# Four-layer encoder trunk: gated feed-forward halves around three kinds of token mixer

A Trainium2 kernel in Tile, and a series of changes to it. Each change is traced through the code, then its result is given.

The kernel keeps the residual `xr` in SBUF and, for each of four layers, adds the outputs of a feed-forward half, a mixer (`mixer_a`, `mixer_b` or `mixer_c`) and a second feed-forward half. Each fp32 operand of the weight products is split into a high part and a rest, and three TensorE products accumulate in PSUM. `Stream` hands out weight pieces: DMA fills `raw`, ScalarE writes `hi`, VectorE writes `lo` (from the second piece on kept as `pending` until `settle`), and eight slots bound how far it runs ahead. TensorE, VectorE and ScalarE follow program order under `tc.manual_schedule`, while Tile supplies the waits between engines and the slot releases. Large activations share single-slot tags such as `h0`, `h1`, `l0`, `l1` and `yg`, so each new owner takes over the bytes of an earlier one.

## The inputs

The reference program's inputs, by name, type and shape:

~~~text
x: float32 [1, 256, 1024]
norm_g: float32 [4, 6, 1024]
ff1_w_in: float32 [4, 1024, 5632]
ff1_w_out: float32 [4, 2816, 1024]
ff2_w_in: float32 [4, 1024, 5632]
ff2_w_out: float32 [4, 2816, 1024]
a_w_qkv: float32 [2, 1024, 3072]
a_rel_bias: float32 [2, 16, 257]
a_w_o: float32 [2, 1024, 1024]
b_w_in: float32 [1, 1024, 2048]
b_ln_g: float32 [1, 1024]
b_ln_b: float32 [1, 1024]
b_w_s: float32 [1, 8, 128, 128]
b_b_s: float32 [1, 8, 128]
b_w_o: float32 [1, 1024, 1024]
c_w_qkv: float32 [1, 1024, 3072]
c_lambda: float32 [1, 4, 64]
c_subln_g: float32 [1, 128]
c_w_o: float32 [1, 1024, 1024]
~~~

## The kernel

This version passes the check below.

~~~python
import math
from contextlib import ExitStack
import concourse.bass as bass
import concourse.tile as tile
from concourse import mybir
from concourse._compat import with_exitstack
from concourse.masks import make_identity
F32 = mybir.dt.float32
BF16 = mybir.dt.bfloat16
F32R = mybir.dt.float32r
AF = mybir.ActivationFunctionType
ALU = mybir.AluOpType
AX = mybir.AxisListType
P = 128
D = 1024
S = 256
DEPTH = 4
KD = D // P
DFF = 2816
NJ = DFF // P
EPS = 1e-6
CHUNK = 64
HA = 16
HC = 8
LAMBDA_LAYER = 2
LAMBDA_INIT = 0.8 - 0.6 * math.exp(-0.3 * LAMBDA_LAYER)
WC = 2048
PIECE = 1024
SLOTS = 8
MASKED = -1e30
FAR = 1e32
@with_exitstack
def encoder_trunk_kernel(
    ctx: ExitStack,
    tc: tile.TileContext,
    x_t: bass.AP,
    gains: bass.AP,
    w: bass.AP,
    a_bias: bass.AP,
    b_ln_g: bass.AP,
    b_ln_b: bass.AP,
    b_ws: bass.AP,
    b_bs: bass.AP,
    c_lambda: bass.AP,
    c_subln: bass.AP,
    out: bass.AP,
):
    nc = tc.nc
    const = ctx.enter_context(tc.tile_pool(name="const", bufs=1))
    wpool = ctx.enter_context(tc.tile_pool(name="wpool", bufs=3))
    act = ctx.enter_context(tc.tile_pool(name="act", bufs=1))
    tmp = ctx.enter_context(tc.tile_pool(name="tmp", bufs=2))
    small = ctx.enter_context(tc.tile_pool(name="small", bufs=2))
    pp = ctx.enter_context(tc.tile_pool(name="pp", bufs=3, space=bass.MemoryType.PSUM))
    pst = ctx.enter_context(tc.tile_pool(name="pst", bufs=2, space=bass.MemoryType.PSUM))
    ctx.enter_context(
        tc.manual_schedule(engines={mybir.EngineType.PE, mybir.EngineType.DVE, mybir.EngineType.Activation})
    )
    class Stream:
        def __init__(self):
            self.pieces = {}
            self.raws = []
            self.now = 0
            self.split_next = 0
            self.allowed = SLOTS
            self.held = True
            self.pending = None
        def load(self):
            c = len(self.raws)
            raw = wpool.tile([P, WC], F32, tag="raw", name="w_raw")
            self.raws.append(raw)
            if c > 0:
                nc.sync.dma_start(raw, w[c])
        def split(self):
            i = self.split_next
            self.split_next += 1
            while len(self.raws) <= i // 2:
                self.load()
            raw = self.raws[i // 2][:, (i % 2) * PIECE:(i % 2 + 1) * PIECE]
            hi = wpool.tile([P, PIECE], F32R, tag="hi", name="w_hi", bufs=SLOTS)
            lo = wpool.tile([P, PIECE], F32R, tag="lo", name="w_lo", bufs=SLOTS)
            if i == 0:
                for a in range(0, PIECE, PIECE // 2):
                    self.high(raw, hi, slice(a, a + PIECE // 2))
                    self.low(raw, hi, lo, slice(a, a + PIECE // 2))
            else:
                self.high(raw, hi, slice(0, PIECE))
                self.settle()
                self.pending = (raw, hi, lo, slice(0, PIECE))
            if i % 2 == 1:
                self.raws[i // 2] = None
            self.pieces[i] = (hi, lo)
        def high(self, raw, hi, cols):
            nc.scalar.copy(hi[:, cols], raw[:, cols])
        def low(self, raw, hi, lo, cols):
            nc.vector.tensor_tensor(lo[:, cols], raw[:, cols], hi[:, cols].bitcast(F32), op=ALU.subtract)
        def settle(self):
            if self.pending:
                self.low(*self.pending)
                self.pending = None
        def pump(self, most=None):
            while not self.held and self.split_next < min(self.allowed, 2 * w.shape[0]) and most != 0:
                self.split()
                most = most and most - 1
        def peek(self, ahead=0):
            if self.now + ahead == self.split_next - 1:
                self.settle()
            return self.pieces[self.now + ahead]
        def done(self, n=1, most=None):
            for _ in range(n):
                del self.pieces[self.now]
                self.now += 1
                self.allowed += 1
            self.pump(most)
        def hold(self):
            self.held = True
        def resume(self):
            self.held = False
            self.pump()
    W = Stream()
    def mm3(o, ah, al, bh, bl, start, stop, skip=False):
        nc.tensor.matmul(o, ah, bh, start=start, stop=False, skip_group_check=skip)
        nc.tensor.matmul(o, al, bh, start=False, stop=False, skip_group_check=skip)
        nc.tensor.matmul(o, ah, bl, start=False, stop=stop, skip_group_check=skip)
    def pair():
        return pp.tile([P, 2, 512], F32, tag="pp", name="pp_t")
    def bank():
        return pst.tile([P, 512], F32, tag="pst", name="pst_t")
    xr = act.tile([P, KD, S], F32, tag="xr", name="xr")
    g_sb = const.tile([P, DEPTH, 6, KD], F32, name="g_sb")
    nc.scalar.dma_start(g_sb, gains)
    W.load()
    def load_x(a, b):
        nc.sync.dma_start(xr[:, a:b, :], x_t[:, a:b, :])
    def load_first(a, b):
        nc.sync.dma_start(W.raws[0][:, a:b], w[0][:, a:b])
    load_x(0, 2)
    load_first(0, PIECE // 2)
    load_first(PIECE // 2, PIECE)
    load_x(2, 5)
    load_x(5, KD)
    load_first(PIECE, WC)
    W.load()
    nc.scalar.preload_act_table(AF.Sqrt)
    ident = const.tile([P, P], F32, name="ident")
    make_identity(nc, ident)
    ones = const.tile([P, 2], F32, name="ones")
    nc.vector.memset(ones, 1.0)
    eps_t = const.tile([P, 1], F32, name="eps_t")
    nc.vector.memset(eps_t, EPS)
    filler = const.tile([P, S], BF16, name="filler")
    nc.vector.memset(filler, 1.0)
    for i in (1, 5):
        nc.vector.tensor_scalar_mul(g_sb[:, :, i, :], g_sb[:, :, i, :], 0.5)
    class Warm:
        def __init__(self):
            self.ps = pair()
        def __call__(self, n):
            for _ in range(n):
                nc.tensor.matmul(self.ps[:, 0, 0:S], filler[:, 0:P], filler, start=True, stop=True)
    def column_sums(ps, sq, first, last):
        for h in range(2):
            nc.tensor.matmul(
                ps[:, h:h + 1], sq[:, h * P:(h + 1) * P], ones[:, 0:1],
                start=(first and h == 0), stop=(last and h == 1), skip_group_check=True,
            )
    def inv_sqrt(srcs, n, scale):
        sd = small.tile([P, n], F32, tag=f"sd{n}", name="sd")
        for cols, src, bias in srcs:
            nc.scalar.activation(sd[:, cols], src, AF.Sqrt, bias=bias, scale=scale)
        r = small.tile([P, n], F32, tag=f"rs{n}", name="rs")
        nc.vector.reciprocal(r, sd)
        return r
    def spread(col, ps):
        nc.tensor.matmul(ps, col.broadcast_to([P, P]), ident, start=True, stop=True)
    def spread2(r):
        ps = bank()
        for h in range(2):
            spread(r[:, h:h + 1], ps[:, h * P:(h + 1) * P])
        return ps[:, 0:S]
    class Normed:
        def __init__(self, update, gain):
            self.h = act.tile([P, KD, S], F32R, tag="xh", name="xh")
            self.l = act.tile([P, KD, S], F32R, tag="xl", name="xl")
            acc = tmp.tile([P, 2, S], F32, tag="sqacc", name="sqacc", bufs=1)
            self.acc = acc
            groups = ((0, 1), (1, 2), (2, 4), (4, 6), (6, 8))
            update.multiply(*groups[0])
            for g, (a, b) in enumerate(groups):
                update.add(a, b)
                for k in range(a, b):
                    nc.scalar.activation(self.h[:, k, :], xr[:, k, :], AF.Copy, scale=gain[:, k:k + 1])
                if g > 1:
                    self.square(a - 2)
                if g > 0:
                    self.low(gain, *groups[g - 1])
                if g + 1 < len(groups):
                    update.multiply(*groups[g + 1])
            self.square(KD - 2)
            self.low(gain, *groups[-1])
            nc.vector.tensor_tensor(self.acc, self.acc, self.sq, op=ALU.add)
            nc.vector.tensor_tensor(self.acc[:, 0, :], self.acc[:, 0, :], self.acc[:, 1, :], op=ALU.add)
            W.resume()
        def square(self, a):
            if a == 0:
                nc.scalar.activation(self.acc, xr[:, 0:2, :], AF.Square)
                return
            if a > 2:
                nc.vector.tensor_tensor(self.acc, self.acc, self.sq, op=ALU.add)
            self.sq = tmp.tile([P, 2, S], F32, tag="sq2", name="sq2")
            nc.scalar.activation(self.sq, xr[:, a:a + 2, :], AF.Square)
        def low(self, gain, a, b):
            for k in range(a, b):
                nc.vector.scalar_tensor_tensor(
                    self.l[:, k, :], xr[:, k, :], gain[:, k:k + 1], self.h[:, k, :].bitcast(F32),
                    op0=ALU.mult, op1=ALU.subtract,
                )
        def sums(self, func, keep):
            ps = bank()
            column_sums(ps, self.acc[:, 0, :], True, True)
            if keep:
                self.bias = small.tile([P, 2], F32, tag="epsv", name="epsv", bufs=2)
                nc.vector.tensor_scalar(self.bias, ps[:, 0:2], EPS / D, EPS * EPS, op0=ALU.mult, op1=ALU.add)
            self.tok = inv_sqrt([(slice(0, 2), ps[:, 0:2], eps_t)], 2, 1.0 / D)
            nc.scalar.preload_act_table(func)
        def spread(self):
            ps = spread2(self.tok)
            self.bc = tmp.tile([P, S], F32, tag="rbc", name="rbc", bufs=1)
            nc.scalar.copy(self.bc, ps)
    class Branch:
        def __init__(self, gain):
            self.gain = gain
        def tile_done(self, d, ps):
            if d == 0:
                self.yg = act.tile([P, KD, S], F32, tag="yg", name="yg")
                self.acc = tmp.tile([P, S], F32, tag="ysq", name="ysq", bufs=1)
            sq = tmp.tile([P, S], F32, tag="sq1", name="sq1") if d > 0 else self.acc
            nc.scalar.activation(sq, ps, AF.Square)
            nc.scalar.activation(self.yg[:, d, :], ps, AF.Copy, scale=self.gain[:, d:d + 1])
            if d == KD - 1:
                self.ss = bank()
                column_sums(self.ss, self.acc, True, False)
                self.warm = Warm()
                self.warm(1)
                column_sums(self.ss, sq, False, True)
            elif d > 0:
                nc.vector.tensor_tensor(self.acc, self.acc, sq, op=ALU.add)
        def finish(self, pre=None):
            if pre is None:
                srcs = [(slice(0, 2), self.ss[:, 0:2], eps_t)]
            else:
                srcs = [(slice(h, h + 1), self.ss[:, h:h + 1], pre[:, h:h + 1]) for h in range(2)]
            f = inv_sqrt(srcs, 2, 1.0 / D)
            self.warm(8)
            fb = spread2(f)
            self.warm(12)
            return Update(self.yg, fb)
    class Update:
        def __init__(self, yg, fb):
            self.yg, self.fb, self.t = yg, fb, {}
        def multiply(self, a, b):
            t = tmp.tile([P, 2, S], F32, tag="upd", name="upd")[:, 0:b - a, :]
            nc.vector.tensor_tensor(
                t, self.yg[:, a:b, :], self.fb.unsqueeze(1).broadcast_to([P, b - a, S]), op=ALU.mult
            )
            self.t[a] = t
        def add(self, a, b):
            nc.vector.tensor_tensor(xr[:, a:b, :], xr[:, a:b, :], self.t.pop(a), op=ALU.add)
    LARGE = {"h0": 4 * D, "h1": 2 * D, "l0": 2 * D, "l1": 4 * D}
    def large(tag, shape, dtype=F32):
        t = act.tile([P, LARGE[tag]], dtype, tag=tag, name=tag)
        n = math.prod(shape)
        return t[:, 0:n].rearrange("p (a b) -> p a b", a=shape[0]) if len(shape) > 1 else t[:, 0:n]
    def blocks(piece):
        return [part.rearrange("p (k c) -> p k c", k=KD) for part in piece]
    def project_pair(n, together, between=lambda piece: None, finish=lambda ps: None):
        ps = pair()
        if together:
            ws = [blocks(W.peek(i)) for i in range(4)]
            for k in range(KD):
                for xs in (n.h, n.l):
                    for i in range(4):
                        o = ps[:, i // 2, i % 2 * S:(i % 2 + 1) * S]
                        for part in ws[i] if xs is n.h else ws[i][:1]:
                            nc.tensor.matmul(
                                o, part[:, k, :], xs[:, k, :], start=(k == 0 and i % 2 == 0 and xs is n.h and part is ws[i][0]),
                                stop=(k == KD - 1 and xs is n.l), skip_group_check=True,
                            )
            W.done(4, 2)
        else:
            for i in range(4):
                wh, wl = blocks(W.peek())
                for k in range(KD):
                    mm3(
                        ps[:, i // 2, i % 2 * S:(i % 2 + 1) * S], wh[:, k, :], wl[:, k, :], n.h[:, k, :], n.l[:, k, :],
                        start=(k == 0), stop=(k == KD - 1),
                    )
                between(i)
                if i == 3:
                    finish(ps)
                W.done(1, 2)
        return ps
    def ffn(l, which, update):
        n = Normed(update, g_sb[:, l, 4 * which, :])
        hs = [large(tag, (n, S), F32R) for tag, n in (("h0", 16), ("h1", 6), ("l0", 8), ("l1", 14))]
        def hidden(k, n=1):
            h, l = (hs[0], k) if k < 16 else (hs[1], k - 16), (hs[2], k) if k < 8 else (hs[3], k - 8)
            return [t[:, a:a + n, :] for t, a in (h, l)]
        first = l == 0 and which == 0
        def gate(jp, ps):
            gs = tmp.tile([P, 2, S], F32, tag="gs", name="gs")
            nc.vector.tensor_tensor(gs, ps[:, :, 0:S], n.bc.unsqueeze(1).broadcast_to([P, 2, S]), op=ALU.mult)
            nc.scalar.activation(gs, gs, AF.Silu)
            hf = tmp.tile([P, 2, S], F32, tag="hf", name="hf", bufs=3)
            nc.vector.tensor_tensor(hf, ps[:, :, S:2 * S], gs, op=ALU.mult)
            hh, hl = hidden(2 * jp, 2)
            nc.scalar.copy(hh, hf)
            nc.vector.tensor_tensor(hl, hf, hh.bitcast(F32), op=ALU.subtract)
        held = [None]
        def between(jp):
            def at(i):
                if jp == 1 and i == 0:
                    n.sums(AF.Silu, keep=True)
                if jp == 1 and i == 1:
                    n.spread()
                    gate(0, held[0])
            return at
        for jp in range(NJ // 2):
            ps = project_pair(n, jp == 0 and not first, between(jp))
            if jp == 0:
                held[0] = ps
            else:
                gate(jp, ps)
        nc.scalar.preload_act_table(AF.Sqrt)
        br = Branch(g_sb[:, l, 4 * which + 1, :])
        b = 0
        for d in range(KD):
            o = pair()[:, 0, 0:S]
            for k in range(NJ):
                wh, wl = blocks(W.peek())
                hh, hl = hidden(k)
                mm3(o, wh[:, b, :], wl[:, b, :], hh[:, 0, :], hl[:, 0, :], start=(k == 0), stop=(k == NJ - 1))
                b += 1
                if b == KD:
                    if d == KD - 1 and k == NJ - 1:
                        W.hold()
                    W.done()
                    b = 0
            br.tile_done(d, o)
        return br.finish(n.bias)
    def project_out(parts, gain, between=lambda k: None):
        br = Branch(gain)
        ws = [blocks(W.peek(e)) for e in range(4)]
        os = [ps[:, e, 0:S] for ps in (pair(), pair()) for e in range(2)]
        for k in range(KD):
            between(k)
            oh, ol = parts(k)
            for (wh, wl), o in zip(ws, os):
                nc.tensor.matmul(o, wh[:, k, :], oh, start=(k == 0), stop=False, skip_group_check=True)
                nc.tensor.matmul(o, wl[:, k, :], oh, start=False, stop=False, skip_group_check=True)
            for (wh, wl), o in zip(ws, os):
                nc.tensor.matmul(o, wh[:, k, :], ol, start=False, stop=(k == KD - 1), skip_group_check=True)
            if k >= 4:
                W.pump(1)
        W.done(4, 2)
        for d in range(4):
            br.tile_done(d, os[d])
        for d in range(4, KD):
            o = pair()[:, 0, 0:S]
            wh, wl = blocks(W.peek())
            for k in range(KD):
                oh, ol = parts(k)
                mm3(o, wh[:, k, :], wl[:, k, :], oh, ol, start=(k == 0), stop=(k == KD - 1))
            if d == KD - 1:
                W.hold()
            br.tile_done(d, o)
            W.done(1, 2 if d < KD - 2 else 0)
        return br.finish()
    def joined(early, outs):
        def parts(k, n=None):
            return [x[:, k % 4] if n is None else x[:, k % 4:k % 4 + n] for x in (early if k < 4 else outs)]
        return parts
    class Wide:
        def __init__(self, n, done):
            self.n, self.done = n, done
        def block(self, piece, kk):
            wh, wl = [part.rearrange("p (k c) -> p k c", k=2)[:, kk % 2, :] for part in piece]
            for xs, ws, first in ((self.n.h, wh, True), (self.n.h, wl, False), (self.n.l, wh, False)):
                for t in range(2):
                    nc.tensor.matmul(
                        self.ps[:, t, :], xs[:, kk, t * P:(t + 1) * P], ws,
                        start=(kk == 0 and first), stop=(kk == KD - 1 and xs is self.n.l), skip_group_check=True,
                    )
        def run(self, between=lambda q: None, most=2):
            self.ps = pair()
            for q in range(4):
                for kk in (2 * q, 2 * q + 1):
                    self.block(W.peek(), kk)
                if q == 3:
                    self.done()
                between(q)
                W.done(1, most)
    BLOCKS = ((0, 0), (1, 1), (1, 0))
    def scale_qk(n, ps):
        qk = tmp.tile([P, 4, S], F32, tag="qk", name="qk")
        nc.vector.tensor_tensor(
            qk, ps.rearrange("p e (u t) -> p (e u) t", u=2), n.bc.unsqueeze(1).broadcast_to([P, 4, S]), op=ALU.mult
        )
        return qk
    def scores(q, k):
        sc = pair()
        for n, (qt, kt) in enumerate(BLOCKS):
            for m in range(2):
                rows = slice(m * 64, (m + 1) * 64)
                nc.tensor.matmul(
                    sc[:, m, n * P:(n + 1) * P], q[rows, qt * P:(qt + 1) * P], k[rows, kt * P:(kt + 1) * P],
                    start=True, stop=True,
                )
        return sc
    def soft_exp(s, scale):
        nm = small.tile([P, 2, 2], F32, tag="nm", name="nm")
        nc.vector.tensor_reduce(nm[:, :, 0], s[:, :, 0:P], axis=AX.X, op=ALU.max, negate=True)
        nc.vector.tensor_reduce(nm[:, :, 1], s[:, :, P:3 * P], axis=AX.X, op=ALU.max, negate=True)
        if scale != 1.0:
            nc.vector.tensor_scalar_mul(nm, nm, scale)
        sums = small.tile([P, 2, 2], F32, tag="sums", name="sums")
        e = tmp.tile([P, 2, 3 * P], F32, tag="hf", name="ex", bufs=3)
        for m in range(2):
            for qt, cols in ((0, slice(0, P)), (1, slice(P, 3 * P))):
                nc.scalar.activation(
                    e[:, m, cols], s[:, m, cols], AF.Exp, bias=nm[:, m, qt:qt + 1], scale=scale,
                    accum_out=sums[:, m, qt:qt + 1],
                )
        return e, sums
    def inverse(sums):
        r = small.tile([P, 2, 2], F32, tag="rsum", name="rsum")
        nc.vector.reciprocal(r, sums)
        return r
    def transpose_probs(p, dst):
        ps = bank()
        for blk, at in ((0, 0), (2, 1), (1, 2)):
            nc.tensor.transpose(ps[:, at * P:(at + 1) * P], p[:, blk * P:(blk + 1) * P], ident)
        nc.scalar.copy(dst, ps[:, 0:3 * P])
    def attention(n, softmax, transposes, v_done, mix, prepare=lambda: None):
        wide = Wide(n, lambda: None)
        wide.run()
        ps_v = wide.ps
        qk, sc, pending, probs = {}, [], {}, {}
        def early(j):
            if j == 0:
                n.sums(AF.Exp, keep=False)
                v_done(0, ps_v)
            if j == 1:
                n.spread()
            if j == 2:
                prepare()
        def finish(t):
            probs[t] = pending.pop(t)()
        def quarter(i, j):
            if j == 0:
                sc.extend(scores(qk[i][:, 2 * e, :], qk[i][:, 2 * e + 1, :]) for e in range(2))
            if j in (1, 2) and i > 0:
                transposes(2 * i - 3 + j, probs.pop(2 * i - 3 + j))
            if j in (0, 1):
                pending[2 * i + j] = softmax(2 * i + j, sc.pop(0))
            if j in (1, 3):
                finish(2 * i + j // 2)
        def scaled(i):
            def at(ps):
                qk[i] = scale_qk(n, ps)
            return at
        project_pair(n, False, early, scaled(0))
        last = KD // 2 - 1
        for i in range(last):
            project_pair(n, False, lambda j: quarter(i, j), scaled(i + 1))
        def late(j):
            quarter(last, j)
            mix(j)
        wide.done = lambda: v_done(1, wide.ps)
        wide.run(late, 0)
        def rest():
            for e in range(2):
                transposes(2 * last + e, probs.pop(2 * last + e))
        return rest
    def mixer_a(l, i, update):
        n = Normed(update, g_sb[:, l, 2, :])
        pt = []
        for tag, heads in (("h0", 10), ("h1", 4)):
            t = large(tag, (heads, 3 * P))
            pt += [t[:, h, :] for h in range(heads)]
        t = act.tile([P, 2, 3 * P], F32, tag="yg", name="pt")
        pt += [t[:, h, :] for h in range(2)]
        rest = large("l1", (4 * D,))
        v = rest[:, 2 * D:4 * D].rearrange("p (t c) -> p t c", t=2)
        bias = [large("l0", (2 * D,)), rest[:, 0:2 * D]]
        bias = [b.rearrange("p (h b k) -> p h b k", h=HA // 2, b=2) for b in bias]
        for a in range(0, HA, 4):
            b = bias[a // 8][:, a % 8:a % 8 + 4]
            nc.scalar.dma_start(b, a_bias[i, :, a:a + 4])
            nc.gpsimd.memset(b[0:CHUNK, :, 0, CHUNK:P], MASKED)
        def softmax(t, sc):
            s = tmp.tile([P, 2, 3 * P], F32, tag="gs", name="s")
            b = bias[t // 4][:, 2 * t % 8:2 * t % 8 + 2]
            nc.vector.scalar_tensor_tensor(
                s[:, :, 0:P], sc[:, :, 0:P], 0.125, b[:, :, 0, :], op0=ALU.mult, op1=ALU.add
            )
            nc.vector.scalar_tensor_tensor(
                s[:, :, P:3 * P], sc[:, :, P:3 * P], 0.125, b.rearrange("p h b k -> p h (b k)"),
                op0=ALU.mult, op1=ALU.add,
            )
            ex, sums = soft_exp(s, 1.0)
            def finish():
                r = inverse(sums)
                for m in range(2):
                    nc.vector.tensor_scalar_mul(ex[:, m, 0:P], ex[:, m, 0:P], r[:, m, 0:1])
                    nc.vector.tensor_scalar_mul(ex[:, m, P:3 * P], ex[:, m, P:3 * P], r[:, m, 1:2])
                return ex
            return finish
        def transposes(t, ex):
            for m in range(2):
                transpose_probs(ex[:, m, :], pt[2 * t + m])
        def v_done(c, ps):
            for t in range(2):
                nc.scalar.activation(v[:, t, c * 512:(c + 1) * 512], ps[:, t, :], AF.Copy, scale=n.tok[:, t:t + 1])
        early, outs = [], []
        def apply(tp):
            ps = pair()
            for e in range(2):
                for m in range(2):
                    h = 2 * (tp + e) + m
                    rows, cols = slice(m * 64, (m + 1) * 64), slice(h * 64, (h + 1) * 64)
                    nc.tensor.matmul(ps[rows, e, 0:S], v[:, 0, cols], pt[h][:, 0:S], start=True, stop=False)
                    nc.tensor.matmul(ps[rows, e, P:S], v[:, 1, cols], pt[h][:, S:3 * P], start=False, stop=True)
            return ps[:, :, 0:S]
        parts = joined(early, outs)
        def split(tp, src):
            oh, ol = parts(tp, 2)
            nc.scalar.copy(oh, src)
            nc.vector.tensor_tensor(ol, src, oh.bitcast(F32), op=ALU.subtract)
        def mix(j):
            if j == 0:
                t = large("l0", (KD, S), F32R)
                early.extend((t[:, 0:4], t[:, 4:8]))
            if j in (0, 2):
                split(j, apply(j))
        def between(k):
            if k == 0:
                outs.extend(
                    act.tile([P, 4, S], F32R, tag=tag, name=name) for tag, name in (("xh", "oh"), ("xl", "ol"))
                )
            if k == 1:
                late()
            if k == 2:
                split(4, apply(4))
            if k == 3:
                split(6, apply(6))
            if k == 6:
                nc.scalar.preload_act_table(AF.Sqrt)
        late = attention(n, softmax, transposes, v_done, mix)
        return project_out(parts, g_sb[:, l, 3, :], between)
    def mixer_b(l, i, update):
        n = Normed(update, g_sb[:, l, 2, :])
        v = large("l0", (2, D))
        mb = large("l1", (4, D))
        lng, lnb = mb[:, 0, :], mb[:, 1, :]
        bs, ws = [mb[:, a, :].rearrange("p (g t) -> p g t", g=KD) for a in (2, 3)]
        nc.scalar.dma_start(ws, b_ws[i])
        nc.scalar.dma_start(lng, b_ln_g[i].unsqueeze(0).broadcast_to([P, D]))
        nc.scalar.dma_start(lnb, b_ln_b[i].unsqueeze(0).broadcast_to([P, D]))
        nc.scalar.dma_start(mb[:, 2, :], b_bs[i].unsqueeze(0).broadcast_to([P, D]))
        nc.gpsimd.affine_select(
            ws, ws, pattern=[[0, KD], [1, P]], compare_op=ALU.is_ge, fill=0.0, base=0, channel_multiplier=-1
        )
        st = small.tile([P, 2, 2, 6], F32, tag="bnst", name="bnst", bufs=1)
        mv = small.tile([P, 2, 2], F32, tag="mv", name="mv", bufs=1)
        def v_done(c, ps):
            for t in range(2):
                nc.scalar.activation(v[:, t, c * 512:(c + 1) * 512], ps[:, t, :], AF.Gelu, scale=n.tok[:, t:t + 1])
                nc.vector.bn_stats(st[:, t, c, :], v[:, t, c * 512:(c + 1) * 512])
        wide = Wide(n, lambda: None)
        wide.run()
        ps_v = wide.ps
        def between(q):
            if q == 0:
                n.sums(AF.Gelu, keep=False)
            if q == 1:
                n.spread()
                v_done(0, ps_v)
        wide.done = lambda: v_done(1, wide.ps)
        wide.run(between)
        for t in range(2):
            nc.vector.bn_aggr(mv[:, t, :], st[:, t, :, :])
        r = inv_sqrt([(slice(0, 2), mv[:, :, 1], eps_t)], 2, 1.0)
        nc.scalar.preload_act_table(AF.Gelu)
        us = act.tile([P, KD, S], F32, tag="yg", name="us")
        y = mb[:, 0:2, :].rearrange("p a (g t) -> p (a g) t", t=S)
        oh, ol = large("h0", (KD, S), F32R), large("h1", (KD, S), F32R)
        def split(jp):
            js = slice(2 * jp, 2 * jp + 2)
            nc.vector.tensor_tensor(y[:, js, :], y[:, js, :], us[:, js, :], op=ALU.mult)
            nc.scalar.copy(oh[:, js, :], y[:, js, :])
            nc.vector.tensor_tensor(ol[:, js, :], y[:, js, :], oh[:, js, :].bitcast(F32), op=ALU.subtract)
        def mix(jp):
            ps = pair()
            for e in range(2):
                g = 2 * jp + e
                for t in range(2):
                    nc.tensor.matmul(
                        ps[:, e, t * P:(t + 1) * P], v[:, t, g * P:(g + 1) * P], ws[:, g, :], start=True, stop=True
                    )
            for e in range(2):
                g = 2 * jp + e
                nc.vector.tensor_tensor(
                    y[:, g, :].rearrange("p (n t) -> p n t", n=2), ps[:, e, 0:S].rearrange("p (n t) -> p n t", n=2),
                    bs[:, g:g + 1, :].broadcast_to([P, 2, P]), op=ALU.add,
                )
        for jp in range(KD // 2):
            ps = pair()
            for e in range(2):
                wh, wl = blocks(W.peek())
                for k in range(KD):
                    mm3(ps[:, e, 0:S], wh[:, k, :], wl[:, k, :], n.h[:, k, :], n.l[:, k, :], start=(k == 0), stop=(k == KD - 1))
                if e == 0 and jp < 2:
                    t = jp
                    nc.vector.tensor_scalar(
                        v[:, t, :], v[:, t, :], mv[:, t, 0:1], r[:, t:t + 1], op0=ALU.subtract, op1=ALU.mult
                    )
                    nc.vector.tensor_tensor(v[:, t, :], v[:, t, :], lng, op=ALU.mult)
                    nc.vector.tensor_tensor(v[:, t, :], v[:, t, :], lnb, op=ALU.add)
                if jp >= 2:
                    mix(2 * (jp - 2) + e)
                    if (jp, e) != (3, 1):
                        split(2 * (jp - 2) + e)
                W.done(1, 2 if jp < 3 else 0)
            u = us[:, 2 * jp:2 * jp + 2, :]
            nc.vector.tensor_tensor(u, ps[:, :, 0:S], n.bc.unsqueeze(1).broadcast_to([P, 2, S]), op=ALU.mult)
            nc.scalar.activation(u, u, AF.Gelu)
        split(3)
        nc.scalar.preload_act_table(AF.Sqrt)
        return project_out(lambda k: (oh[:, k, :], ol[:, k, :]), g_sb[:, l, 3, :])
    def mixer_c(l, i, update):
        n = Normed(update, g_sb[:, l, 2, :])
        pt = large("h0", (HC, 3 * P))
        early, outs = large("h1", (KD, S), F32R), []
        early = [early[:, 0:4], early[:, 4:8]]
        v = large("l0", (2, D))
        mb = large("l1", (4 * D,))
        o = mb[:, 0:2 * D].rearrange("p (g t c) -> p g t c", g=4, t=2)
        dist = mb[:, 2 * D:2 * D + 3 * P].rearrange("p (b k) -> p b k", b=3)
        for b, (qt, kt) in enumerate(BLOCKS):
            nc.gpsimd.iota(
                dist[:, b, :], pattern=[[-1, P]], base=(qt - kt) * P, channel_multiplier=1,
                allow_small_or_imprecise_dtypes=True,
            )
        nc.scalar.activation(dist, dist, AF.Abs)
        nc.gpsimd.memset(dist[0:CHUNK, 0:2, CHUNK:P], FAR)
        lam_in = mb[:, 3 * D:3 * D + 2 * P]
        nc.scalar.dma_start(lam_in, c_lambda[i].unsqueeze(0).broadcast_to([P, 256]))
        lam_in = lam_in.rearrange("p (a b d) -> p a b d", a=2, b=2)
        lam_p = mb[:, 3 * D + 2 * P:3 * D + 3 * P].rearrange("p (a d) -> p a d", a=2)
        sub_g = small.tile([P, 1], F32, tag="sub_g", name="sub_g", bufs=1)
        nc.scalar.dma_start(sub_g, c_subln[i])
        lam = small.tile([P, 1], F32, tag="lam", name="lam", bufs=1)
        def prepare():
            nc.vector.tensor_tensor(lam_p, lam_in[:, :, 0, :], lam_in[:, :, 1, :], op=ALU.mult)
            lam_e = small.tile([P, 2], F32, tag="lam_e", name="lam_e", bufs=1)
            nc.vector.reduce_sum(lam_e, lam_p, axis=AX.X)
            nc.scalar.activation(lam_e, lam_e, AF.Exp)
            nc.vector.tensor_tensor(lam, lam_e[:, 0:1], lam_e[:, 1:2], op=ALU.subtract)
            nc.vector.tensor_scalar_add(lam, lam, LAMBDA_INIT)
            nc.vector.tensor_scalar_mul(sub_g, sub_g, 1.0 - LAMBDA_INIT)
        def softmax(h, sc):
            slope = 2.0 ** (-8.0 * (h + 1) / HC)
            s = tmp.tile([P, 2, 3 * P], F32, tag="gs", name="s")
            nc.vector.scalar_tensor_tensor(
                s, dist.rearrange("p b k -> p (b k)").unsqueeze(1).broadcast_to([P, 2, 3 * P]), -8.0 * slope,
                sc[:, :, 0:3 * P], op0=ALU.mult, op1=ALU.add,
            )
            ex, sums = soft_exp(s, 0.125)
            def finish():
                r = inverse(sums)
                rl = small.tile([P, 2], F32, tag="rl", name="rl")
                nc.vector.tensor_scalar_mul(rl, r[:, 1, :], lam)
                for qt, cols in ((0, slice(0, P)), (1, slice(P, 3 * P))):
                    nc.vector.tensor_scalar_mul(ex[:, 1, cols], ex[:, 1, cols], rl[:, qt:qt + 1])
                    nc.vector.scalar_tensor_tensor(
                        ex[:, 0, cols], ex[:, 0, cols], r[:, 0, qt:qt + 1], ex[:, 1, cols], op0=ALU.mult, op1=ALU.subtract
                    )
                return ex
            return finish
        def transposes(h, ex):
            transpose_probs(ex[:, 0, :], pt[:, h, :])
        def v_done(c, ps):
            for t in range(2):
                nc.scalar.activation(v[:, t, c * 512:(c + 1) * 512], ps[:, t, :], AF.Copy, scale=n.tok[:, t:t + 1])
        def apply(g):
            ps = pair()[:, :, 0:2 * P]
            for t in range(2):
                for e in range(2):
                    cols = slice((2 * g + e) * P, (2 * g + e + 1) * P)
                    dst = ps[:, t, e * P:(e + 1) * P]
                    nc.tensor.matmul(dst, pt[:, 2 * g + e, t * P:(t + 1) * P], v[:, 0, cols], start=True, stop=(t == 0))
                    if t == 1:
                        nc.tensor.matmul(dst, pt[:, 2 * g + e, S:3 * P], v[:, 1, cols], start=False, stop=True)
            sq = tmp.tile([P, 2, 2 * P], F32, tag="upd", name="sqo")
            nc.scalar.activation(sq, ps, AF.Square)
            nc.scalar.copy(o[:, g], ps)
            nc.vector.reduce_sum(ss[:, 4 * g:4 * g + 4], sq.rearrange("p t (e c) -> p (t e) c", e=2), axis=AX.X)
        def normed(a, b):
            r = inv_sqrt([(slice(0, 4 * (b - a)), ss[:, 4 * a:4 * b], eps_t)], 4 * (b - a), 1.0 / P)
            for g in range(a, b):
                og = o[:, g].rearrange("p t (e c) -> p (t e) c", e=2)
                rg = r[:, 4 * (g - a):4 * (g - a) + 4]
                nc.vector.tensor_tensor(og, og, rg.unsqueeze(2).broadcast_to([P, 4, P]), op=ALU.mult)
        parts = joined(early, outs)
        def split(g):
            ps = bank()
            for e in range(2):
                for t in range(2):
                    nc.tensor.transpose(ps[:, (2 * e + t) * P:(2 * e + t + 1) * P], o[:, g, t, e * P:(e + 1) * P], ident)
            oh, ol = parts(2 * g, 2)
            ps = ps.rearrange("p (e t) -> p e t", e=2)
            nc.scalar.activation(oh, ps, AF.Copy, scale=sub_g)
            nc.vector.scalar_tensor_tensor(ol, ps, sub_g, oh.bitcast(F32), op0=ALU.mult, op1=ALU.subtract)
        def mix(j):
            if j < 2:
                apply(j)
            if j == 2:
                nc.scalar.preload_act_table(AF.Sqrt)
                normed(0, 2)
            if j == 3:
                split(0)
                split(1)
        def between(k):
            if k == 0:
                outs.extend(
                    act.tile([P, 4, S], F32R, tag=tag, name=name) for tag, name in (("xh", "oh"), ("xl", "ol"))
                )
            if k == 1:
                apply(2)
                late()
            if k == 2:
                apply(3)
                normed(2, 3)
                normed(3, 4)
            if k == 3:
                split(2)
            if k == 5:
                split(3)
        ss = small.tile([P, 16], F32, tag="sso", name="sso", bufs=1)
        late = attention(n, softmax, transposes, v_done, mix, prepare)
        return project_out(parts, g_sb[:, l, 3, :], between)
    mixers = (mixer_a, mixer_b, mixer_c)
    def update(a, b):
        if a in (1, 2):
            W.split()
    update.multiply = lambda a, b: None
    update.add = update
    for l in range(DEPTH):
        update = ffn(l, 0, update)
        update = mixers[l % 3](l, l // 3, update)
        update = ffn(l, 1, update)
    update.multiply(0, 2)
    for a in range(0, KD, 2):
        if a + 2 < KD:
            update.multiply(a + 2, a + 4)
        update.add(a, a + 2)
        nc.sync.dma_start(out[:, a:a + 2, :], xr[:, a:a + 2, :])
def _lay_out(i):
    import numpy as np
    def rows(a):
        return np.ascontiguousarray(a)
    def narrow(w):
        return w.reshape(KD, P, KD // 2, 2, P).transpose(2, 1, 3, 0, 4).reshape(-1, P, WC)
    def wide(w):
        return w.reshape(2, 4, P, 2, 512).transpose(3, 0, 2, 1, 4).reshape(-1, P, WC)
    def two(w, tiles):
        return w.reshape(KD, P, 2, tiles, P).transpose(3, 1, 2, 0, 4).reshape(-1, P, WC)
    def deep(w):
        return w.reshape(NJ, P, KD, P).transpose(2, 0, 1, 3).reshape(-1, 16, P, P).transpose(0, 2, 1, 3).reshape(-1, P, WC)
    def attn(w):
        v = wide(w[:, 2 * D:])
        return [v[:2], two(w[:, :2 * D], KD), v[2:]]
    parts = []
    for l in range(DEPTH):
        j = l // 3
        parts += [two(i["ff1_w_in"][l], NJ), deep(i["ff1_w_out"][l])]
        if l % 3 == 0:
            parts += attn(i["a_w_qkv"][j]) + [narrow(i["a_w_o"][j])]
        elif l % 3 == 1:
            parts += [wide(i["b_w_in"][j][:, D:]), narrow(i["b_w_in"][j][:, :D]), narrow(i["b_w_o"][j])]
        else:
            parts += attn(i["c_w_qkv"][j]) + [narrow(i["c_w_o"][j])]
        parts += [two(i["ff2_w_in"][l], NJ), deep(i["ff2_w_out"][l])]
    rel = np.arange(P)[:, None] - np.arange(P)[None, :]
    rel = np.stack([np.clip(rel, -128, 128), np.clip(rel + P, -128, 128)], axis=1) + 128
    bias = i["a_rel_bias"][:, :, rel].transpose(0, 2, 1, 3, 4)
    return {
        "x_t": rows(i["x"].reshape(S, KD, P).transpose(2, 1, 0)),
        "gains": rows(i["norm_g"].reshape(DEPTH, 6, KD, P).transpose(3, 0, 1, 2)),
        "w": np.concatenate(parts),
        "a_bias": rows(bias),
        "b_ln_g": rows(i["b_ln_g"]),
        "b_ln_b": rows(i["b_ln_b"]),
        "b_ws": rows(i["b_w_s"].transpose(0, 3, 1, 2)),
        "b_bs": rows(i["b_b_s"].reshape(-1, D)),
        "c_lambda": rows(i["c_lambda"].reshape(-1, 256)),
        "c_subln": rows(i["c_subln_g"].reshape(-1, P, 1)),
    }
def kernel(**inputs):
    import numpy as np
    import concourse.bacc as bacc
    from concourse.bass_utils import run_bass_kernel_spmd
    laid = _lay_out({k: np.asarray(v) for k, v in inputs.items()})
    nc = bacc.Bacc("TRN2", target_bir_lowering=False, num_devices=1)
    arrays, args = {}, []
    for name, a in laid.items():
        arrays[f"in_{name}"] = a
        args.append(nc.dram_tensor(f"in_{name}", a.shape, mybir.dt.from_np(a.dtype), kind="ExternalInput").ap())
    args.append(nc.dram_tensor("out_y", (P, KD, S), F32, kind="ExternalOutput").ap())
    with tile.TileContext(nc) as tc:
        encoder_trunk_kernel(tc, *args)
    r = run_bass_kernel_spmd(nc, [arrays], core_ids=[0])
    y = r.results[0]["out_y"]
    return np.ascontiguousarray(y.transpose(2, 1, 0)).reshape(1, S, D)
~~~

## The check

Each version is built for the chip and then run in the instruction-level simulator with its race detector on. The run must end, and the outputs must be finite and agree with the reference within bounds. A version can fail by a data race (a PSUM bank conflict among them), a semaphore race, a deadlock, NaN or inf, wrong values, a read of memory that it has not written, or a refusal by the build. The simulator fills memory that was never written with NaN and refuses most reads of bytes that still belong to an earlier tile. Tile gives a tile its slot at its first write; tiles of one tag take their slots in the order in which the code first writes them, while other ready work may be reordered; a deadlock over slots is found when the kernel is built.

## Change 1, to the kernel above

~~~diff
--- before.py
+++ after.py
@@ -111,6 +111,8 @@
                 del self.pieces[self.now]
                 self.now += 1
                 self.allowed += 1
+            if most == 0:
+                self.settle()
             self.pump(most)
         def hold(self):
             self.held = True
@@ -362,9 +364,10 @@
                 nc.tensor.matmul(o, wh[:, k, :], ol, start=False, stop=(k == KD - 1), skip_group_check=True)
             if k >= 4:
                 W.pump(1)
-        W.done(4, 2)
+        W.settle()
         for d in range(4):
             br.tile_done(d, os[d])
+        W.done(4, 2)
         for d in range(4, KD):
             o = pair()[:, 0, 0:S]
             wh, wl = blocks(W.peek())
@@ -374,7 +377,7 @@
             if d == KD - 1:
                 W.hold()
             br.tile_done(d, o)
-            W.done(1, 2 if d < KD - 2 else 0)
+            W.done(1, max(0, KD - 2 - d))
         return br.finish()
     def joined(early, outs):
         def parts(k, n=None):
@@ -396,9 +399,9 @@
             for q in range(4):
                 for kk in (2 * q, 2 * q + 1):
                     self.block(W.peek(), kk)
+                between(q)
                 if q == 3:
                     self.done()
-                between(q)
                 W.done(1, most)
     BLOCKS = ((0, 0), (1, 1), (1, 0))
     def scale_qk(n, ps):
@@ -627,14 +630,16 @@
                     )
                     nc.vector.tensor_tensor(v[:, t, :], v[:, t, :], lng, op=ALU.mult)
                     nc.vector.tensor_tensor(v[:, t, :], v[:, t, :], lnb, op=ALU.add)
+                if e == 1:
+                    u = us[:, 2 * jp:2 * jp + 2, :]
+                    nc.vector.tensor_tensor(u, ps[:, :, 0:S], n.bc.unsqueeze(1).broadcast_to([P, 2, S]), op=ALU.mult)
+                    nc.scalar.activation(u, u, AF.Gelu)
                 if jp >= 2:
-                    mix(2 * (jp - 2) + e)
-                    if (jp, e) != (3, 1):
-                        split(2 * (jp - 2) + e)
-                W.done(1, 2 if jp < 3 else 0)
-            u = us[:, 2 * jp:2 * jp + 2, :]
-            nc.vector.tensor_tensor(u, ps[:, :, 0:S], n.bc.unsqueeze(1).broadcast_to([P, 2, S]), op=ALU.mult)
-            nc.scalar.activation(u, u, AF.Gelu)
+                    m = 2 * (jp - 2) + e
+                    mix(m)
+                    if m > 0:
+                        split(m - 1)
+                W.done(1, 2 if jp < 2 else 0)
         split(3)
         nc.scalar.preload_act_table(AF.Sqrt)
         return project_out(lambda k: (oh[:, k, :], ol[:, k, :]), g_sb[:, l, 3, :])
@@ -661,13 +666,14 @@
         sub_g = small.tile([P, 1], F32, tag="sub_g", name="sub_g", bufs=1)
         nc.scalar.dma_start(sub_g, c_subln[i])
         lam = small.tile([P, 1], F32, tag="lam", name="lam", bufs=1)
+        eps_s = small.tile([P, 4, 2, 2], F32, tag="eps_s", name="eps_s", bufs=1)
         def prepare():
             nc.vector.tensor_tensor(lam_p, lam_in[:, :, 0, :], lam_in[:, :, 1, :], op=ALU.mult)
             lam_e = small.tile([P, 2], F32, tag="lam_e", name="lam_e", bufs=1)
             nc.vector.reduce_sum(lam_e, lam_p, axis=AX.X)
             nc.scalar.activation(lam_e, lam_e, AF.Exp)
-            nc.vector.tensor_tensor(lam, lam_e[:, 0:1], lam_e[:, 1:2], op=ALU.subtract)
-            nc.vector.tensor_scalar_add(lam, lam, LAMBDA_INIT)
+            nc.vector.tensor_tensor(lam, lam_e[:, 1:2], lam_e[:, 0:1], op=ALU.subtract)
+            nc.vector.tensor_scalar_add(lam, lam, -LAMBDA_INIT)
             nc.vector.tensor_scalar_mul(sub_g, sub_g, 1.0 - LAMBDA_INIT)
         def softmax(h, sc):
             slope = 2.0 ** (-8.0 * (h + 1) / HC)
@@ -678,13 +684,15 @@
             )
             ex, sums = soft_exp(s, 0.125)
             def finish():
-                r = inverse(sums)
-                rl = small.tile([P, 2], F32, tag="rl", name="rl")
-                nc.vector.tensor_scalar_mul(rl, r[:, 1, :], lam)
+                r = small.tile([P, 2], F32, tag="rl", name="rl")
+                nc.vector.reciprocal(r, sums[:, 1, :])
+                nc.vector.scalar_tensor_tensor(r, r, lam, sums[:, 0, :], op0=ALU.mult, op1=ALU.mult)
+                nc.vector.scalar_tensor_tensor(
+                    eps_s[:, h // 2, :, h % 2], sums[:, 0, :], P * EPS, sums[:, 0, :], op0=ALU.mult, op1=ALU.mult
+                )
                 for qt, cols in ((0, slice(0, P)), (1, slice(P, 3 * P))):
-                    nc.vector.tensor_scalar_mul(ex[:, 1, cols], ex[:, 1, cols], rl[:, qt:qt + 1])
                     nc.vector.scalar_tensor_tensor(
-                        ex[:, 0, cols], ex[:, 0, cols], r[:, 0, qt:qt + 1], ex[:, 1, cols], op0=ALU.mult, op1=ALU.subtract
+                        ex[:, 0, cols], ex[:, 1, cols], r[:, qt:qt + 1], ex[:, 0, cols], op0=ALU.mult, op1=ALU.add
                     )
                 return ex
             return finish
@@ -707,7 +715,10 @@
             nc.scalar.copy(o[:, g], ps)
             nc.vector.reduce_sum(ss[:, 4 * g:4 * g + 4], sq.rearrange("p t (e c) -> p (t e) c", e=2), axis=AX.X)
         def normed(a, b):
-            r = inv_sqrt([(slice(0, 4 * (b - a)), ss[:, 4 * a:4 * b], eps_t)], 4 * (b - a), 1.0 / P)
+            cols = slice(4 * a, 4 * b)
+            eps = eps_s.rearrange("p g t e -> p (g t e)")
+            nc.vector.tensor_tensor(ss[:, cols], ss[:, cols], eps[:, cols], op=ALU.add)
+            r = inv_sqrt([(slice(0, 4 * (b - a)), ss[:, cols], 0.0)], 4 * (b - a), 1.0 / P)
             for g in range(a, b):
                 og = o[:, g].rearrange("p t (e c) -> p (t e) c", e=2)
                 rg = r[:, 4 * (g - a):4 * (g - a) + 4]
@@ -730,18 +741,18 @@
                 normed(0, 2)
             if j == 3:
                 split(0)
-                split(1)
         def between(k):
             if k == 0:
                 outs.extend(
                     act.tile([P, 4, S], F32R, tag=tag, name=name) for tag, name in (("xh", "oh"), ("xl", "ol"))
                 )
             if k == 1:
+                split(1)
                 apply(2)
                 late()
             if k == 2:
+                normed(2, 3)
                 apply(3)
-                normed(2, 3)
                 normed(3, 4)
             if k == 3:
                 split(2)
~~~

The change folds the first softmax normalisation of `mixer_c` into `eps_s`, negates `lam`, and reorders weight settling, `Wide.run`, `mixer_b` and the `split` and `normed` calls. Two things are to be checked: whether `eps_s` carries the squared scale that `o` has, in the column order of `ss`, and whether every `split(g)` precedes the first `parts` read of its blocks in `project_out`.

`prepare` makes `lam` the negative of the difference weight, call it -L. `finish` forms `r` as -L times s0/s1 from `sums`, and adds `ex[:, 1]` times `r` to `ex[:, 0]`, giving s0 times the normalised difference. `o` is linear in it, so `ss` carries s0 squared. `eps_s` holds `P * EPS` times s0 squared; after the add and the 1/P the root is s0 times the wanted one, and its reciprocal cancels s0. Flattening `p (g t e)` gives column 4g + 2t + e, the order in which `reduce_sum` fills `ss`. The ranges (0, 2), (2, 3) and (3, 4) are disjoint, and each follows its `apply` and `finish` calls.

`project_out` calls `between(k)` before `parts(k)`. `split(0)` in `mix(3)` covers blocks 0 and 1, `split(1)` at `k` 1 covers 2 and 3, `split(2)` at 3 covers 4 and 5, and `split(3)` at 5 covers 6 and 7. Each group is normed earlier. In `mixer_b`, `m` 1 to 3 issue `split(0)` to `split(2)`, and `split(3)` follows: once each, after their `mix` and `us`. Four unpumped `done` calls there leave the four pieces that `project_out` peeks, and the added `settle` calls write a pending `lo` earlier than before. In `attention`, `v_done(1, wide.ps)` still precedes the first readers of its columns, `apply(2)` at `k` 1 in `mixer_c` and `apply(4)` at `k` 2 in `mixer_a`.

Verdict: it passes the check.

Result: the version passed the check.

## Change 2, on top of change 1

~~~diff
--- before.py
+++ after.py
@@ -477,8 +477,18 @@
         for i in range(last):
             project_pair(n, False, lambda j: quarter(i, j), scaled(i + 1))
         def late(j):
-            quarter(last, j)
+            if j == 0:
+                sc.extend(scores(qk[last][:, 2 * e, :], qk[last][:, 2 * e + 1, :]) for e in range(2))
+            if j < 2:
+                transposes(2 * last - 2 + j, probs.pop(2 * last - 2 + j))
+            if j == 0:
+                for t in (2 * last, 2 * last + 1):
+                    pending[t] = softmax(t, sc.pop(0))
+            if j == 1:
+                finish(2 * last)
             mix(j)
+            if j == 2:
+                finish(2 * last + 1)
         wide.done = lambda: v_done(1, wide.ps)
         wide.run(late, 0)
         def rest():
~~~

The change rewrites `late` in `attention` so that both last softmaxes are issued in the first quarter, with the transposes in the first two quarters and the `finish` calls in the second and third. Two things are to be checked: whether the live `ex` tiles of tag `hf` fit its three slots in program order, and whether `finish(2 * last + 1)` precedes every use of its probabilities and its `eps_s` columns.

With `last` equal to 3, `transposes(3)` and `finish(5)` are already issued when `late(0)` starts, so the `ex` tiles of 4 and 5 are live. `late(0)` issues `transposes(4)` before the two softmaxes. `softmax(6)` takes the slot of 3 and `softmax(7)` that of 4, leaving 5, 6 and 7 live: three tiles for `bufs=3`. `transposes(5)` follows at `j` 1. The `pp` pool holds `wide.ps` and two score tiles, and both softmaxes read their scores before `mix(0)` asks for a pair. `sums` has two slots, for 6 and 7, since 4 and 5 were finished earlier.

`finish(2 * last)` is issued at `j` 1 and `finish(2 * last + 1)` at `j` 2, filling `probs[6]` and `probs[7]`. They are popped in `rest`, which both attention mixers call at `k` 1 of `project_out`. In `mixer_c`, `normed(0, 2)` in `mix(2)` reads columns 0 to 7, heads 0 to 3; heads 6 and 7 are read by `normed(3, 4)` at `k` 2. The late `finish` runs on VectorE alone, so the `AF.Sqrt` preload before it disturbs no `Exp`.

Verdict: it passes the check.

Result: the version passed the check.

## Change 3, on top of change 1

~~~diff
--- before.py
+++ after.py
@@ -364,7 +364,6 @@
                 nc.tensor.matmul(o, wh[:, k, :], ol, start=False, stop=(k == KD - 1), skip_group_check=True)
             if k >= 4:
                 W.pump(1)
-        W.settle()
         for d in range(4):
             br.tile_done(d, os[d])
         W.done(4, 2)
@@ -377,7 +376,7 @@
             if d == KD - 1:
                 W.hold()
             br.tile_done(d, o)
-            W.done(1, max(0, KD - 2 - d))
+            W.done(1, 2 if d < KD - 2 else 0)
         return br.finish()
     def joined(early, outs):
         def parts(k, n=None):
@@ -399,9 +398,9 @@
             for q in range(4):
                 for kk in (2 * q, 2 * q + 1):
                     self.block(W.peek(), kk)
-                between(q)
                 if q == 3:
                     self.done()
+                between(q)
                 W.done(1, most)
     BLOCKS = ((0, 0), (1, 1), (1, 0))
     def scale_qk(n, ps):
@@ -630,16 +629,15 @@
                     )
                     nc.vector.tensor_tensor(v[:, t, :], v[:, t, :], lng, op=ALU.mult)
                     nc.vector.tensor_tensor(v[:, t, :], v[:, t, :], lnb, op=ALU.add)
-                if e == 1:
-                    u = us[:, 2 * jp:2 * jp + 2, :]
-                    nc.vector.tensor_tensor(u, ps[:, :, 0:S], n.bc.unsqueeze(1).broadcast_to([P, 2, S]), op=ALU.mult)
-                    nc.scalar.activation(u, u, AF.Gelu)
                 if jp >= 2:
-                    m = 2 * (jp - 2) + e
-                    mix(m)
-                    if m > 0:
-                        split(m - 1)
+                    mix(2 * (jp - 2) + e)
+                    if jp + e < 4:
+                        split(jp - 2 + e)
                 W.done(1, 2 if jp < 2 else 0)
+            u = us[:, 2 * jp:2 * jp + 2, :]
+            nc.vector.tensor_tensor(u, ps[:, :, 0:S], n.bc.unsqueeze(1).broadcast_to([P, 2, S]), op=ALU.mult)
+            nc.scalar.activation(u, u, AF.Gelu)
+        split(2)
         split(3)
         nc.scalar.preload_act_table(AF.Sqrt)
         return project_out(lambda k: (oh[:, k, :], ol[:, k, :]), g_sb[:, l, 3, :])
@@ -741,18 +739,18 @@
                 normed(0, 2)
             if j == 3:
                 split(0)
+                split(1)
         def between(k):
             if k == 0:
                 outs.extend(
                     act.tile([P, 4, S], F32R, tag=tag, name=name) for tag, name in (("xh", "oh"), ("xl", "ol"))
                 )
             if k == 1:
-                split(1)
                 apply(2)
                 late()
             if k == 2:
+                apply(3)
                 normed(2, 3)
-                apply(3)
                 normed(3, 4)
             if k == 3:
                 split(2)
~~~

The change restores several earlier orderings in `project_out`, `Wide.run` and `mixer_c`, and in `mixer_b` moves the `us` computation after the `e` loop with new `split` conditions. Two things are to be checked: whether each index of `split` in `mixer_b` is issued exactly once, after its `mix` and `us`, and whether every pending `lo` is written before a matmul reads it without `W.settle()`.

In `mixer_b` the guard `if jp + e < 4:` is true at (`jp`, `e`) = (2, 0), (2, 1) and (3, 0), where `split(jp - 2 + e)` is `split(0)`, `split(1)` and `split(1)`. `split(2)` and `split(3)` follow the loop. Each call comes after its `mix` and its `us` pair, but `split` writes `y[:, js, :]` as its own product with `us[:, js, :]`. Between the two calls of `split(1)`, `mix(2)` writes only blocks 4 and 5 of `y`. Blocks 2 and 3 are thus multiplied by `us` twice, and the second call puts that product into `oh` and `ol`, which `project_out` reads at `k` 2 and 3.

`split` of the weight stream settles the previous `pending` before storing a new one, so only piece `split_next - 1` can lack its `lo`. `peek` calls `settle` for exactly that piece, so every matmul's `lo` is written without the dropped `W.settle()`. The weights are right; two of the eight blocks entering the second mixer's output projection are scaled by the square of the gate.

Verdict: it gives wrong values.

Result: the version gave wrong values.

~~~text
output 0 (1, 256, 1024): relative error 2.022e-01 (under 2e-2 is asked for); farthest at (0, 34, 314): -0.00912708044052124 for -3.367236614227295
~~~

## Change 4, on top of change 1

~~~diff
--- before.py
+++ after.py
@@ -364,7 +364,6 @@
                 nc.tensor.matmul(o, wh[:, k, :], ol, start=False, stop=(k == KD - 1), skip_group_check=True)
             if k >= 4:
                 W.pump(1)
-        W.settle()
         for d in range(4):
             br.tile_done(d, os[d])
         W.done(4, 2)
@@ -377,7 +376,7 @@
             if d == KD - 1:
                 W.hold()
             br.tile_done(d, o)
-            W.done(1, max(0, KD - 2 - d))
+            W.done(1, 2 if d < KD - 2 else 0)
         return br.finish()
     def joined(early, outs):
         def parts(k, n=None):
@@ -399,9 +398,9 @@
             for q in range(4):
                 for kk in (2 * q, 2 * q + 1):
                     self.block(W.peek(), kk)
-                between(q)
                 if q == 3:
                     self.done()
+                between(q)
                 W.done(1, most)
     BLOCKS = ((0, 0), (1, 1), (1, 0))
     def scale_qk(n, ps):
@@ -741,18 +740,18 @@
                 normed(0, 2)
             if j == 3:
                 split(0)
+                split(1)
         def between(k):
             if k == 0:
                 outs.extend(
                     act.tile([P, 4, S], F32R, tag=tag, name=name) for tag, name in (("xh", "oh"), ("xl", "ol"))
                 )
             if k == 1:
-                split(1)
                 apply(2)
                 late()
             if k == 2:
+                apply(3)
                 normed(2, 3)
-                apply(3)
                 normed(3, 4)
             if k == 3:
                 split(2)
~~~

The change drops `W.settle()` from `project_out`, restores its pumping rule, and puts back the earlier order of `Wide.run`, `split(1)`, `apply(3)` and `normed(2, 3)`. Two things are to be checked: whether every pending `lo` is written before `W.peek` hands its piece to a matmul, and whether `ss` and `eps_s` are complete for the groups each `normed` reads.

`split` of the stream calls `self.settle()` before it stores a new `pending`, so only piece `split_next - 1` can lack its `lo`, and `peek` settles that piece when asked for it. On entry to `project_out` four unpumped `done` calls have left four pieces; `W.peek(3)` is the newest and is settled. The four `W.pump(1)` calls bring the count to eight, and `W.done(4, 2)` leaves six. At `d` 4 to 7 the peeks see six, seven, eight and seven pieces, so the one taken is never the newest. Every `lo` read by a matmul has been issued before it.

`normed(0, 2)` in `mix(2)` follows `apply(0)` and `apply(1)`, which fill `ss` columns 0 to 7, and the `finish` of heads 0 to 3. `normed(2, 3)` at `k` 2 follows `apply(2)` at `k` 1 and the `finish` of heads 4 and 5. `normed(3, 4)` follows `apply(3)` and the `finish` of heads 6 and 7 in `late(1)` and `late(3)`. `split(1)` in `mix(3)` reads group 1 after its norm, and blocks 2 and 3 are read only from `k` 2.

Verdict: it passes the check.

Result: the version passed the check.

## Change 5, to the kernel above

~~~diff
--- before.py
+++ after.py
@@ -666,8 +666,8 @@
             lam_e = small.tile([P, 2], F32, tag="lam_e", name="lam_e", bufs=1)
             nc.vector.reduce_sum(lam_e, lam_p, axis=AX.X)
             nc.scalar.activation(lam_e, lam_e, AF.Exp)
-            nc.vector.tensor_tensor(lam, lam_e[:, 0:1], lam_e[:, 1:2], op=ALU.subtract)
-            nc.vector.tensor_scalar_add(lam, lam, LAMBDA_INIT)
+            nc.vector.tensor_tensor(lam, lam_e[:, 1:2], lam_e[:, 0:1], op=ALU.subtract)
+            nc.vector.tensor_scalar_add(lam, lam, -LAMBDA_INIT)
             nc.vector.tensor_scalar_mul(sub_g, sub_g, 1.0 - LAMBDA_INIT)
         def softmax(h, sc):
             slope = 2.0 ** (-8.0 * (h + 1) / HC)
@@ -737,11 +737,12 @@
                     act.tile([P, 4, S], F32R, tag=tag, name=name) for tag, name in (("xh", "oh"), ("xl", "ol"))
                 )
             if k == 1:
+                split(1)
                 apply(2)
                 late()
             if k == 2:
+                normed(2, 3)
                 apply(3)
-                normed(2, 3)
                 normed(3, 4)
             if k == 3:
                 split(2)
~~~

The change computes `lam` with its operands and constant negated, adds `split(1)` to `between` at `k` 1, and puts `normed(2, 3)` ahead of `apply(3)`. Two things are to be checked: whether the sign of `lam` agrees with how `finish` combines the two halves of `ex`, and whether running `split(1)` in both `mix` and `between` leaves `oh` and `ol` correct.

`prepare` now writes `lam` as `lam_e[:, 1:2]` minus `lam_e[:, 0:1]` and adds `-LAMBDA_INIT`, so `lam` is -L, where L is the weight of the second softmax. `finish` is untouched: `rl` is `r[:, 1, :]` times `lam`, `ex[:, 1, cols]` is multiplied by `rl`, and the last instruction scales `ex[:, 0, cols]` by `r[:, 0, qt:qt + 1]` and applies `ALU.subtract`. With p0 and p1 the two normalised softmaxes, the result is p0 - (-L) p1 = p0 + L p1. Each row sums to 1 + L in place of 1 - L. The later norm rescales each head's row but cannot turn a sum of two value averages into their difference.

`split(1)` in `mixer_c` transposes `o[:, 1]` and writes `oh` and `ol` from it; it does not change `o`, and `sub_g` was scaled once in `prepare`. The call at `k` 1 rewrites blocks 2 and 3 with the same values before `k` 2 reads them. `normed(2, 3)` follows `apply(2)`. Those orders hold, and the sign alone corrupts every head of `mixer_c`.

Verdict: it gives wrong values.

Result: the version gave wrong values.

~~~text
output 0 (1, 256, 1024): relative error 2.320e-01 (under 2e-2 is asked for); farthest at (0, 103, 254): 0.8043625354766846 for -2.2505505084991455
~~~
